# A change to a kernel

A Trainium2 kernel in raw Bass. Each change is traced through the code before it is run; then its result is given, and at the end why.

## The inputs

From the reference program:

~~~python
D_MODEL = 1024
BATCH = 1
SEQ = 2048
DEPTH = 1
HEAD_DIM = 64
ATTN_WIDTH = D_MODEL // 2
N_HEADS = ATTN_WIDTH // HEAD_DIM
N_KV_HEADS = 2
KV_GROUP = N_HEADS // N_KV_HEADS
KV_WIDTH = N_KV_HEADS * HEAD_DIM
WINDOW = 128
ATTN_BLOCK = 128
ROPE_THETA = 10000.0
NEG_INF = -1e30
LRU_WIDTH = D_MODEL - ATTN_WIDTH
LRU_BLOCKS = 8
LRU_BLOCK_DIM = LRU_WIDTH // LRU_BLOCKS
CONV_WIDTH = 4
LRU_C = 8.0
MIX_WIDTH = ATTN_WIDTH + LRU_WIDTH
IN_WIDTH = ATTN_WIDTH + 2 * KV_WIDTH + 2 * LRU_WIDTH
N_EXPERTS = 64
TOP_K = 8
N_GROUPS = 8
TOPK_GROUPS = 4
D_EXPERT = D_MODEL // 4
ROUTED_SCALE = 2.5
MOE_BLOCK = 128
ALPHA = (2.0 * DEPTH) ** 0.25
BETA = (8.0 * DEPTH) ** -0.25
NORM_EPS = 1e-5
kernel_name = "hymba_swa_rglru_moe_deepnorm"
_drawn_inputs = setup_inputs
def setup_inputs(seed: int = 0) -> dict:
    key = jax.random.key(seed)
    ks = jax.random.split(key, 32)
    L = DEPTH
    f32 = jnp.float32
    def nrm(k, shape, scale):
        return jax.random.normal(k, shape, f32) * scale
    u = jax.random.uniform(ks[8], (L, LRU_WIDTH), f32, minval=0.9, maxval=0.999)
    s = u ** (1.0 / LRU_C)
    lam = jnp.log(s) - jnp.log1p(-s)
    return {
        "x": nrm(ks[0], (BATCH, SEQ, D_MODEL), 1.0),
        "w_in": nrm(ks[1], (L, D_MODEL, IN_WIDTH), D_MODEL ** -0.5),
        "conv_w": nrm(ks[2], (L, CONV_WIDTH, LRU_WIDTH), CONV_WIDTH ** -0.5),
        "conv_b": nrm(ks[3], (L, LRU_WIDTH), 0.02),
        "w_rg": nrm(ks[4], (L, LRU_BLOCKS, LRU_BLOCK_DIM, LRU_BLOCK_DIM), LRU_BLOCK_DIM ** -0.5),
        "b_rg": nrm(ks[5], (L, LRU_WIDTH), 0.02),
        "w_ig": nrm(ks[6], (L, LRU_BLOCKS, LRU_BLOCK_DIM, LRU_BLOCK_DIM), LRU_BLOCK_DIM ** -0.5),
        "b_ig": nrm(ks[7], (L, LRU_WIDTH), 0.02),
        "lam": lam,
        "sinks": nrm(ks[9], (L, N_HEADS), 0.5),
        "g_attn": 1.0 + nrm(ks[10], (L, ATTN_WIDTH), 0.02),
        "g_lru": 1.0 + nrm(ks[11], (L, LRU_WIDTH), 0.02),
        "w_out": nrm(ks[12], (L, MIX_WIDTH, D_MODEL), MIX_WIDTH ** -0.5 * BETA),
        "ln1_g": 1.0 + nrm(ks[13], (L, D_MODEL), 0.02),
        "ln1_b": nrm(ks[14], (L, D_MODEL), 0.02),
        "w_router": nrm(ks[15], (L, D_MODEL, N_EXPERTS), D_MODEL ** -0.5),
        "e_bias": nrm(ks[16], (L, N_EXPERTS), 0.01),
        "w_gate": nrm(ks[17], (L, N_EXPERTS, D_MODEL, D_EXPERT), D_MODEL ** -0.5),
        "w_up": nrm(ks[18], (L, N_EXPERTS, D_MODEL, D_EXPERT), D_MODEL ** -0.5),
        "w_down": nrm(ks[19], (L, N_EXPERTS, D_EXPERT, D_MODEL), D_EXPERT ** -0.5 * BETA),
        "ws_gate": nrm(ks[20], (L, D_MODEL, D_EXPERT), D_MODEL ** -0.5),
        "ws_up": nrm(ks[21], (L, D_MODEL, D_EXPERT), D_MODEL ** -0.5),
        "ws_down": nrm(ks[22], (L, D_EXPERT, D_MODEL), D_EXPERT ** -0.5 * BETA),
        "ln2_g": 1.0 + nrm(ks[23], (L, D_MODEL), 0.02),
        "ln2_b": nrm(ks[24], (L, D_MODEL), 0.02),
    }
def setup_inputs(seed=0):
    import zlib
    import numpy as np
    out = dict(_drawn_inputs(seed))
    spreads = {}
    factors = {'b_rg': 4.924, 'b_ig': 4.215, 'sinks': 4.88, 'ln2_g': 2.912, 'ln2_b': 2.849}
    for name, (base, spread) in spreads.items():
        noise = np.random.default_rng([zlib.crc32(name.encode()), seed]).standard_normal(out[name].shape)
        drawn = base * np.exp(spread * noise) if base else spread * noise
        out[name] = __import__('jax').numpy.asarray(drawn.astype(out[name].dtype))
    for name, factor in factors.items():
        out[name] = (out[name] * factor).astype(out[name].dtype)
    return out
~~~

## The kernel

This version passes the check below. Parts that the changes do not touch are left out, as marked.

~~~python
from contextlib import ExitStack
import numpy as np
import concourse.bass as bass
from concourse import mybir
P = 128
D = 1024
SEQ = 2048
TILES = SEQ // P
KC = D // P
HD = 64
HEADS = 8
KVH = 2
# ... lines 13 to 21 left out
EXPERTS = 64
TOP_K = 8
EGROUPS = 8
EG_SIZE = EXPERTS // EGROUPS
TOPK_GROUPS = 4
FE = 256
ROUTED_SCALE = 2.5
BLOCKS = SEQ * TOP_K // P + EXPERTS
ROW_W = D + EXPERTS
ROWS = SEQ + P
ALPHA = 2.0 ** 0.25
EPS = 1e-5
NEG = -1e30
# ... lines 35 to 46 left out
AX = mybir.AxisListType
class Marks:
    def __init__(self, sem, per_turn, lead=0):
        self.sem, self.per_turn, self.lead = sem, per_turn, lead
    def wait(self, eng, turn, count):
        eng.wait_ge(self.sem, turn * self.per_turn + (count + self.lead))
def carry_wait(eng, passed):
    eng.sem_inc(passed, 1)
class Bank:
    def __init__(self, ctx, nc, name, shape, uses, sem, lead=0):
        self.tile = ctx.enter_context(nc.psum_tensor(name, shape, F))
        self.full = Marks(sem(name + "_full").sem, uses, lead)
        self.done = Marks(sem(name + "_done").sem, uses, lead)
# ... lines 60 to 67 left out
def bcast(ap, axis, n):
    pairs = [list(x) for x in ap.ap]
    pairs.insert(axis, [0, n])
    return bass.AP(tensor=ap.tensor, offset=ap.offset, ap=pairs)
def mixer(nc, passed, x, w_in, conv_w, conv_b, w_rg, b_rg, w_ig, b_ig, lam, sinks, g_attn, g_lru,
          ident_h, cos_h, sin_h, mask_h, maskf_h, mixed, ssa, ssl):
    spent = []
    with ExitStack() as ctx:
        def sb(name, shape, dt=F):
            return ctx.enter_context(nc.sbuf_tensor(name, shape, dt))
        def sem(name, per_turn=1):
            spent.append(nc.alloc_semaphore(name=name))
            return Marks(spent[-1], per_turn)
# ... lines 81 to 89 left out
        wr = sb("wr", [P, LC, P])
        wi = sb("wi", [P, LC, P])
        ident = sb("ident", [P, P])
# ... lines 93 to 95 left out
        low = sb("low", [P, P], I32)
# ... lines 97 to 100 left out
        sp = sb("sp", [P, 8, LC])
        nsink = sb("nsink", [P, HEADS])
        first = sb("first", [P, GROUPS])
# ... lines 104 to 111 left out
        V = sb("V", [P, GROUP + 1, P])
        S = sb("S", [P, HEADS, P])
# ... lines 114 to 117 left out
        mx, nm, ds, es, den, dtot, rden = (small[:, i, :] for i in range(7))
# ... lines 119 to 130 left out
        last = GROUP - 1
# ... lines 132 to 135 left out
        psT = [Bank(ctx, nc, f"psT{i}", [P, 8, P], 8, sem, GROUP // 2) for i in range(2)]
# ... lines 137 to 141 left out
        consts_in = sem("consts_in", 0)
# ... lines 143 to 165 left out
        ring = sem("ring", 2)
# ... lines 167 to 204 left out
            def load_x(t, g):
                b, u = T[f"x{t}"]
                b.wait_full(sp_, g, u)
                carry_wait(sp_, passed)
                with sp_.If(g < GROUPS - 1):
                    row = nc.s_assert_within(((g + 2) & (GROUPS - 1)) * GT + t * P, 0, SEQ - P,
                                             skip_runtime_bounds_check_because="the group's number is masked")
                    sp_.dma_start(xs[t][:], x[0, bass.ds(row, P), :]).then_inc(x_in[t].sem, 16)
                with sp_.Else():
                    sp_.nop()
# ... lines 215 to 666 left out
class Step:
    def __init__(self, turn, k):
        self.n, self.turn, self.slot = turn * 2 + k, turn + k // 2, k % 2
    def next(self):
        return Step(self.turn, 1) if self.slot == 0 else Step(self.turn, 2)
    def wait(self, eng, sem, behind=0, per=1, of=None):
        eng.wait_ge(sem, (self.n + 1 - behind) * per + ((of - per) if of else 0))
    def wait_two_behind(self, eng, sem):
        if not (isinstance(self.n, int) and self.n == 0):
            eng.wait_ge(sem, self.n - 1)
    def wait_slot(self, eng, sems, behind=0, per=1):
        eng.wait_ge(sems[self.slot], (self.turn + 1 - behind) * per)
def nothing(s):
    pass
def two_deep(eng, steps, head, tail):
# ... lines 682 to 689 left out
    for f in heads:
        f(Step(0, 0))
    with eng.Fori(0, steps // 2 - 1) as i:
        for k in range(2):
            both(Step(i, k + 1), Step(i, k))
    last = steps // 2 - 1
    both(Step(last, 1), Step(last, 0))
    for f in tails:
        f(Step(last, 1))
def loads_ahead(eng, steps, load, store, last_store=None):
    load(Step(0, 0))
    with eng.Fori(0, steps // 2 - 2) as i:
        for k in range(2):
            load(Step(i, k + 1))
            store(Step(i, k))
    turn = steps // 2 - 2
    load(Step(turn, 1))
# ... lines 707 to 713 stand in the diff
        def ps(name, shape):
            return ctx.enter_context(nc.psum_tensor(name, shape, F))
        def sem(name):
            return ctx.enter_context(nc.semaphore(name))
        wo = raw_gu[:].rearrange("p s k n -> p (s k n)").rearrange("p (k n) -> p k n", n=D)
        wo_hi = sb("wo_hi", [P, KC, D], FR)
        wo_lo = sb("wo_lo", [P, KC, D], FR)
        wr = sb("wrouter", [P, KC, EXPERTS])
        ident = sb("ident2", [P, P])
# ... lines 723 to 729 stand in the diff
        mT = [sb(f"mT{i}", [P, KC, P]) for i in range(2)]
# ... lines 731 to 767 stand in the diff
        mlo_s = sem("mlo_s")
# ... lines 769 to 823 stand in the diff
            nc.gpsimd.memset(nhalf[:], -0.5).then_inc(consts_set, 1)
# ... lines 825 to 841 stand in the diff
                act.dma_start(wr[:], w_router[0].rearrange("(k p) n -> p k n", p=P)).then_inc(consts_in, 16)
                act.dma_start(ident[:], ident_h).then_inc(consts_in, 16)
# ... lines 844 to 1009 stand in the diff
        def ps(name, shape):
            return ctx.enter_context(nc.psum_tensor(name, shape, F))
        def sem(name):
            return ctx.enter_context(nc.semaphore(name))
        BF = mybir.dt.bfloat16
        s_gu = sb("s_gu", [P, 2, KC, 2 * FE], FR)
        s_d = sb("s_d", [P, 2, FE // P, D], FR)
# ... lines 1017 to 1021 left out
        ident = sb("ident3", [P, P])
# ... lines 1023 to 1044 left out
        hT = [sb(f"hT4_{i}", [P, KC, P]) for i in range(2)]
# ... lines 1046 to 1054 left out
        OB = [sb(f"OB{i}", [P, TOP_K, BLOCKS], FR) for i in range(2)]
# ... lines 1056 to 1064 left out
        consts_in = sem("consts3_in")
# ... lines 1066 to 1098 left out
        def _(sp):
# ... lines 1100 to 1104 left out
            def load_h(n):
# ... lines 1106 to 1108 left out
                sp.dma_start(h[n % 2][:], htab[n * P:(n + 1) * P, 0:D]).then_inc(h_in[n % 2], 16)
            def store(n):
                sp.wait_ge(out_s, n + 1)
                sp.dma_start(acc[n * P:(n + 1) * P, :], out[n % 2][:]).then_inc(acc_out[n % 2], 16)
            load_hT(0)
            sp.dma_start(trif[:], tri_h[:, 0, :]).then_inc(consts_in, 16)
            sp.dma_start(token[:], token_h).then_inc(consts_in, 16)
            sp.dma_start(ident[:], ident_h).then_inc(consts_in, 16)
# ... lines 1117 to 1119 left out
            sp.dma_start(htab[SEQ:ROWS, :].rearrange("p (a b) -> p a b", b=EXPERTS),
                         bcast(zeros, 1, ROW_W // EXPERTS)).then_inc(pads_out, 16)
            sp.dma_start(acc[SEQ:ROWS, :].rearrange("p (a b) -> p a b", b=EXPERTS),
                         bcast(zeros, 1, D // EXPERTS)).then_inc(pads_out, 16)
            prefetch_first(sp)
            load_hT(2)
            load_hT(3)
            sp.wait_ge(shared_hi_s, PIECES)
            sp.wait_ge(shared_lo_s, PIECES)
            prefetch_second(sp)
            for n in range(TILES):
                store(n)
                if n + 2 < TILES:
                    load_h(n + 2)
                if n + 4 < TILES:
# ... lines 1135 to 1140 stand in the diff
            for n, (raw, hi, lo) in enumerate(gu_pieces + d_pieces):
                pool.wait_ge(shared_hi_s, n + 1)
                nc.gpsimd.tensor_tensor(lo, raw, hi, ALU.subtract).then_inc(shared_lo_s, 1)
            pool.wait_ge(shared_lo_s, PIECES)
        @block.scalar
        def _(act):
            act.dma_start(iota[:], bcast(iota_h, 0, P)).then_inc(late_in, 16)
            act.dma_start(blockno[:], blockno_h).then_inc(late_in, 16)
            act.dma_start(pad[:], pad_h).then_inc(late_in, 16)
            nc.scalar.activation(cumb[:], cum[:], ACT.Copy).then_inc(cast_s, 1)
            def high(n):
                act.wait_ge(hT_in[n % 2], 16 * (n // 2 + 1))
                if n >= 2:
                    act.wait_ge(gu_s, n - 1)
                nc.scalar.activation(hT_hi[n % 2][:], hT[n % 2][:], ACT.Copy).then_inc(hThi_s, 1)
# ... lines 1156 to 1160 left out
            def high_HT(n):
# ... lines 1162 to 1164 left out
                nc.scalar.activation(HT_hi[:], psH[:, 0:FE].rearrange("p (a b) -> p a b", a=2), ACT.Copy).then_inc(HThi_s, 1)
# ... lines 1166 to 1180 left out
        def _(dve):
            done = [0]
            def link(ins):
                done[0] += 1
                ins.then_inc(seq, 1)
                dve.wait_ge(seq, done[0])
            def low(n):
                dve.wait_ge(hThi_s, n + 1)
                nc.vector.tensor_tensor(hT_lo[n % 2][:], hT[n % 2][:], hT_hi[n % 2][:], ALU.subtract).then_inc(hTlo_s, 1)
# ... lines 1190 to 1377 left out
        def sb(name, shape, dt=F):
            return ctx.enter_context(nc.sbuf_tensor(name, shape, dt))
        def ps(name, shape):
            return ctx.enter_context(nc.psum_tensor(name, shape, F))
        def sem(name):
            return ctx.enter_context(nc.semaphore(name))
        HALF = KC // 2
# ... lines 1385 to 1388 left out
        ident = sb("ident5", [P, P])
# ... lines 1390 to 1398 left out
        gi = [sb(f"gi{i}", [P, 1], I32) for i in range(2)]
# ... lines 1400 to 1409 left out
        turned = [sem(f"turned{i}") for i in range(2)]
# ... lines 1411 to 1439 left out
            def next(self):
                return within((self.word >> NEXT_BIT) & (EXPERTS - 1), 0, EXPERTS - 1)
# ... lines 1442 to 1531 left out
            def high(src, dst, done):
                carry_wait(act, passed)
                nc.scalar.activation(dst, src, ACT.Copy).then_inc(done, 1)
# ... lines 1535 to 1587 left out
            def low(n, src, hi, dst):
                nc.vector.tensor_tensor(dst, src, hi, ALU.subtract).then_inc(dlo_s if n == 2 else gulo_s, 1)
# ... lines 1590 to 1731 left out
def final_norm(nc, passed, ln2_g, ln2_b, acc, out):
    PAIRS = TILES // 2
    with ExitStack() as ctx:
        def sb(name, shape, dt=F):
            return ctx.enter_context(nc.sbuf_tensor(name, shape, dt))
        def sem(name):
            return ctx.enter_context(nc.semaphore(name))
        gain = sb("gain6", [P, D])
        bias = sb("bias6", [P, D])
        nhalf = sb("nhalf6", [P, 1])
# ... lines 1742 to 1744 left out
        st = sb("st6", [P, 2, 6])
        mv = sb("mv6", [P, PAIRS, 2])
# ... lines 1747 to 1750 left out
        ve = sb("ve6", [P, TILES])
        rstd = sb("rstd6", [P, TILES])
        nmr = sb("nmr6", [P, TILES])
# ... lines 1754 to 1760 left out
        stat_s = sem("stat6_s")
# ... lines 1762 to 1767 left out
        zn_s = sem("zn6_s")
        zg_s = sem("zg6_s")
# ... lines 1770 to 1786 left out
            def link(ins):
                done[0] += 1
                ins.then_inc(small_s, 1)
                pool.wait_ge(small_s, done[0])
            def factors(t, mean, ready):
                link(nc.gpsimd.tensor_tensor(rstd[:, t:t + 1], ve[:, t:t + 1], nhalf[:], ALU.pow))
                nc.gpsimd.tensor_tensor(nmr[:, t:t + 1], mean, rstd[:, t:t + 1], ALU.mult).then_inc(ready, 1)
# ... lines 1794 to 1819 left out
        def _(act):
# ... lines 1821 to 1833 left out
            def normalise(t):
                act.wait_ge((even_s, odd_s)[t % 2], t // 2 + 1)
                nc.scalar.activation(o[:, t, :], z[:, t, :], ACT.Identity, scale=rstd[:, t:t + 1],
                                     bias=nmr[:, t:t + 1]).then_inc(zn_s, 1)
# ... lines 1838 to 1875 left out
def decoder_layer(nc, x, w_in, conv_w, conv_b, w_rg, b_rg, w_ig, b_ig, lam, sinks, g_attn, g_lru, w_out,
                  ln1_g, ln1_b, w_router, e_bias, w_gate, w_up, w_down, ws_gate, ws_up, ws_down, ln2_g, ln2_b,
                  ident_h, cos_h, sin_h, mask_h, maskf_h, before_h, tri_h, token_h, blockno_h, iota_h, pad_h, out):
    mixed = nc.dram_tensor("mixed", [TILES, P, KC, P], F).ap()
    htab = nc.dram_tensor("htab", [ROWS, ROW_W], F).ap()
    hT_d = nc.dram_tensor("hT_d", [TILES, P, KC, P], F).ap()
    acc = nc.dram_tensor("acc", [ROWS, D], F).ap()
    with ExitStack() as ctx:
        def sb(name, shape, dt=F):
            return ctx.enter_context(nc.sbuf_tensor(name, shape, dt))
        ssa = sb("ssa", [P, TILES])
        ssl = sb("ssl", [P, TILES])
        idx = sb("idx", [P, WORDS], I32)
        table = sb("table", [1, WORDS + W_SLOTS + EXPERTS], I32)
        n_turns = sb("n_turns", [1, 1], I32)
        passed = ctx.enter_context(nc.semaphore("passed"))
        spent = mixer(nc, passed, x, w_in, conv_w, conv_b, w_rg, b_rg, w_ig, b_ig, lam, sinks, g_attn, g_lru,
              ident_h, cos_h, sin_h, mask_h, maskf_h, mixed, ssa, ssl)
        raw_gu = sb("raw_gu", [P, W_SLOTS, KC, 2 * FE])
        raw_d = sb("raw_d", [P, W_SLOTS, FE // P, D])
        loaded = [ctx.enter_context(nc.semaphore(n)) for n in ("gate_in", "up_in", "down_in")]
# ... lines 1897 to 1902 stand in the diff
            load_expert(eng, w_gate, w_up, w_down, 0, 0, raw_gu, raw_d, loaded)
        def prefetch_second(eng):
            for sm in loaded:
                eng.wait_ge(sm, 16)
            load_expert(eng, w_gate, w_up, w_down, 1, 1, raw_gu, raw_d, loaded)
        with ExitStack() as routing:
            def sbr(name, shape):
                return routing.enter_context(nc.sbuf_tensor(name, shape, F))
            mask = sbr("mask", [P, TILES, EXPERTS])
            cum = sbr("cum", [P, TILES + 1, EXPERTS])
            dpf = sbr("dpf", [P, TILES, TOP_K])
# ... lines 1914 to 1922 stand in the diff
    f = np.float32
    inv = (10000.0 ** (-np.arange(0, HD, 2) / HD)).astype(f)
    ang = np.arange(SEQ, dtype=f)[:, None] * inv[None, :]
    i = np.arange(P)
    low = i[None, :] <= i[:, None]
    g = np.arange(EGROUPS)
    return {
        "ident_h": np.eye(P, dtype=f),
        "cos_h": np.cos(ang),
        "sin_h": np.sin(ang),
        "mask_h": low.astype(np.int32),
        "maskf_h": np.stack([low.T, ~low.T], 1).astype(f),
# ... lines 1935 to 1941 left out
_INS = ["x", "w_in", "conv_w", "conv_b", "w_rg", "b_rg", "w_ig", "b_ig", "lam", "sinks", "g_attn", "g_lru", "w_out",
        "ln1_g", "ln1_b", "w_router", "e_bias", "w_gate", "w_up", "w_down", "ws_gate", "ws_up", "ws_down",
        "ln2_g", "ln2_b"]
_OUTS = [((1, SEQ, D), "float32")]
def kernel(**inputs):
# ... lines 1947 to 1953 left out
    for name in _INS + list(consts):
        a = _np.ascontiguousarray(inputs[name] if name in inputs else consts[name])
        arrays[f"in_{name}_dram"] = a
        args.append(nc.dram_tensor(f"in_{name}_dram", a.shape, _mybir.dt.from_np(a.dtype), kind="ExternalInput").ap())
    for i, (shape, dtype) in enumerate(_OUTS):
        dt = _mybir.dt.from_np(_np.dtype(dtype))
        args.append(nc.dram_tensor(f"out_{i}_dram", shape, dt, kind="ExternalOutput").ap())
# ... lines 1961 to 1964 left out
~~~

## The check

Each version is built for the chip and then run in the instruction-level simulator with its race detector on. The run must end, and the outputs must be finite and agree with the reference within bounds. A version can fail by a data race, a semaphore race, a deadlock, NaN or inf, wrong values, a read of memory that it has not written, or a refusal by the build. The simulator fills memory that was never written with NaN and refuses most reads of bytes that still belong to an earlier tile.

## Change 1, to the kernel above

~~~diff
--- before.py
+++ after.py
@@ -707,7 +707,9 @@
     for n in range(4):
         (store if n < 2 or last_store is None else last_store)(Step(turn, n))
 def output_and_route(nc, passed, x, w_out, ln1_g, ln1_b, w_router, e_bias, ident_h, before_h, mixed, ssa, ssl,
-                     htab, hT_d, mask, cum, raw_gu, prefetch, row_out, hT_out, spent):
+                     htab, hT_d, mask, cum, raw_gu, prefetch, row_out, hT_out, wt_out, spent):
+    HALF = KC // 2
+    routes = [(t, 2) for t in range(0, TILES - 2, 2)] + [(TILES - 2, 1), (TILES - 1, 1)]
     with ExitStack() as ctx:
         def sb(name, shape, dt=F):
             return ctx.enter_context(nc.sbuf_tensor(name, shape, dt))
@@ -723,7 +725,7 @@
         before = sb("before", [P, EGROUPS, EGROUPS])
         gain = sb("gain1", [P, D])
         bias = sb("bias1", [P, D])
-        ebias = sb("ebias", [P, EXPERTS])
+        ebias = sb("ebias", [P, 2, EXPERTS])
         rms = sb("rms", [P, 2, TILES])
         eps = sb("eps2", [P, 1])
         nhalf = sb("nhalf2", [P, 1])
@@ -731,37 +733,34 @@
         xt = [sb(f"xt{i}", [P, D]) for i in range(2)]
         mT_hi = [sb(f"mT_hi{i}", [P, KC, P], FR) for i in range(2)]
         mT_lo = [sb(f"mT_lo{i}", [P, KC, P], FR) for i in range(2)]
-        xa = sb("xa", [P, D])
         z = sb("z", [P, D])
-        zn = sb("zn", [P, D])
-        row = [sb(f"row{i}", [P, ROW_W]) for i in range(2)]
+        h = [sb(f"h2_{i}", [P, D]) for i in range(2)]
         hT = [sb(f"hT{i}", [P, KC, P]) for i in range(2)]
         st = sb("st", [P, 2, 6])
         mv = sb("mv", [P, 2])
         ve = sb("ve", [P, 1])
         rstd = sb("rstd", [P, 1])
-        nmr = sb("nmr", [P, 1])
-        sc = sb("sc", [P, EXPERTS])
-        sel = sb("sel", [P, EXPERTS])
-        g8 = sb("g8", [P, EGROUPS, 8])
-        gs = sb("gs", [P, EGROUPS])
-        c1 = sb("c1", [P, EGROUPS, EGROUPS])
-        c2 = sb("c2", [P, EGROUPS, EGROUPS])
-        grank = sb("grank", [P, EGROUPS])
-        gm = sb("gm", [P, EGROUPS])
-        gneg = sb("gneg", [P, EGROUPS])
-        msel = sb("msel", [P, EXPERTS])
-        rep = sb("rep", [P, EXPERTS])
-        top = sb("top", [P, 8])
-        wts = sb("wts", [P, EXPERTS])
-        wsum = sb("wsum", [P, 1])
-        wrec = sb("wrec", [P, 1])
+        sc = [sb(f"sc{i}", [P, 2, EXPERTS]) for i in range(2)]
+        sel = sb("sel", [P, 2 * EGROUPS, 2, EG_SIZE])
+        pairs = sb("pairs", [P, 2 * EGROUPS, EG_SIZE // 2, EG_SIZE])
+        gs = sb("gs", [P, 2, EGROUPS])
+        c1 = sb("c1", [P, 2, EGROUPS, EGROUPS])
+        c2 = sb("c2", [P, 2, EGROUPS, EGROUPS])
+        grank = sb("grank", [P, 2 * EGROUPS])
+        gneg = sb("gneg", [P, 2 * EGROUPS])
+        msel = sb("msel", [P, 2, EXPERTS])
+        rep = sb("rep", [P, 2, EXPERTS])
+        top = sb("top", [P, 2, 8])
+        wts = sb("wts", [P, 2, EXPERTS])
+        wsum = sb("wsum", [P, 2])
+        wrec = sb("wrec", [P, 2])
+        wrow = [sb(f"wrow{i}", [P, 2, EXPERTS]) for i in range(2)]
         psA = ps("psA", [P, 2, 512])
         psL = ps("psL", [P, 2, 512])
         psT = ps("psT_2", [P, KC, P])
         psR = ps("psR", [P, 512])
         consts_in = sem("consts2_in")
-        wo_in = [sem(f"wo_in{i}") for i in range(KC // 2)]
+        wo_in = [sem(f"wo_in{i}") for i in range(HALF)]
         wohi_s = sem("wohi_s")
         wolo_s = sem("wolo_s")
         mhi_s = sem("mhi_s")
@@ -769,55 +768,71 @@
         consts_set = sem("consts2_set")
         mixed_in = [sem(f"mixed_in{i}") for i in range(2)]
         xt_in = [sem(f"xt_in{i}") for i in range(2)]
-        proj_s = sem("proj_s")
+        projA_s = sem("projA_s")
+        projL_s = sem("projL_s")
         xa_s = sem("xa_s")
-        z_s = sem("z_s")
+        z1_s = sem("z1_s")
+        z2_s = sem("z2_s")
         stat_s = sem("stat_s")
-        pool_s = sem("pool_s")
-        nmr_s = sem("nmr_s")
-        zn_s = sem("zn_s")
+        ve_s = sem("ve_s")
+        rstd_s = sem("rstd_s")
+        zg_s = sem("zg_s")
         h_s = sem("h_s")
         hTps_s = sem("hTps_s")
         hT_s = sem("hT_s")
         logit_s = sem("logit_s")
         sc_s = sem("sc_s")
-        topk_s = sem("topk_s")
-        w_s = sem("w_s")
-        z1_s = sem("z1_s")
-        zg_s = sem("zg_s")
+        chain_s = sem("chain_s")
         wt_s = sem("wt_s")
-        TOPK_STEPS = 15
+        used_s = sem("used_s")
         block = ctx.enter_context(nc.Block())
         @block.sync
         def _(sp):
-            def load_wo(h):
-                sp.dma_start(wo[:, 2 * h:2 * h + 2, :],
-                             w_out[0, 2 * h * P:(2 * h + 2) * P, :].rearrange("(k p) n -> p k n", p=P)).then_inc(wo_in[h], 16)
+            def load_wo(q):
+                sp.dma_start(wo[:, 2 * q:2 * q + 2, :],
+                             w_out[0, 2 * q * P:(2 * q + 2) * P, :].rearrange("(k p) n -> p k n", p=P)).then_inc(wo_in[q], 16)
+            def load_mixed(n):
+                if n >= 2:
+                    sp.wait_ge(mlo_s, n - 1)
+                sp.dma_start(mT[n % 2][:], mixed[n]).then_inc(mixed_in[n % 2], 16)
+            def load_x(n):
+                if n >= 2:
+                    sp.wait_ge(z1_s, n - 1)
+                sp.dma_start(xt[n % 2][:], x[0, n * P:(n + 1) * P, :]).then_inc(xt_in[n % 2], 16)
+            def store_h(n):
+                sp.wait_ge(h_s, n + 1)
+                sp.dma_start(htab[n * P:(n + 1) * P, 0:D], h[n % 2][:]).then_inc(row_out[n % 2], 16)
+            def store_hT(n):
+                sp.wait_ge(hT_s, n + 1)
+                sp.dma_start(hT_d[n], hT[n % 2][:]).then_inc(hT_out[n % 2], 16)
+            def store_weights(r):
+                t, w = routes[r]
+                sp.wait_ge(wt_s, r + 1)
+                sp.dma_start(htab[t * P:(t + w) * P, D:ROW_W].rearrange("(t p) e -> p t e", p=P),
+                             wrow[r % 2][:, 0:w, :]).then_inc(wt_out[r % 2], 16)
             load_wo(0)
-            sp.dma_start(mT[0][:], mixed[0]).then_inc(mixed_in[0], 16)
-            for h in range(1, KC // 2):
-                load_wo(h)
-            sp.dma_start(xt[0][:], x[0, 0:P, :]).then_inc(xt_in[0], 16)
-            sp.dma_start(mT[1][:], mixed[1]).then_inc(mixed_in[1], 16)
-            sp.dma_start(xt[1][:], x[0, P:2 * P, :]).then_inc(xt_in[1], 16)
-            def stores(s):
-                s.wait(sp, w_s)
-                carry_wait(sp, passed)
-                sp.dma_start(htab[bass.ds(s.n * P, P), :], row[s.slot][:]).then_inc(row_out[s.slot], 16)
-                s.wait(sp, hT_s)
-                carry_wait(sp, passed)
-                sp.dma_start(hT_d[bass.ds(s.n, 1)].rearrange("a p k t -> p (a k) t"),
-                             hT[s.slot][:]).then_inc(hT_out[s.slot], 16)
-            def loads(s):
-                s.wait(sp, mlo_s)
-                carry_wait(sp, passed)
-                sp.dma_start(mT[s.slot][:], mixed[bass.ds(s.n + 2, 1)].rearrange("a p k t -> p (a k) t")).then_inc(mixed_in[s.slot], 16)
-                s.wait(sp, xa_s)
-                carry_wait(sp, passed)
-                sp.dma_start(xt[s.slot][:], x[0, bass.ds((s.n + 2) * P, P), :]).then_inc(xt_in[s.slot], 16)
+            load_mixed(0)
+            for q in range(1, HALF):
+                load_wo(q)
+            load_x(0)
+            load_mixed(1)
+            load_x(1)
             sp.wait_ge(wolo_s, KC)
             prefetch(sp)
-            loads_ahead(sp, TILES, loads, stores)
+            load_mixed(2)
+            for n in range(TILES + 1):
+                if n:
+                    store_h(n - 1)
+                if n + 3 < TILES:
+                    load_mixed(n + 3)
+                if n + 2 < TILES:
+                    load_x(n + 2)
+                if n:
+                    store_hT(n - 1)
+                if n % 2 == 0 and n >= 4:
+                    store_weights(n // 2 - 2)
+            for r in range(len(routes) - 2, len(routes)):
+                store_weights(r)
         @block.gpsimd
         def _(pool):
             nc.gpsimd.memset(eps[:], EPS).then_inc(consts_set, 1)
@@ -825,17 +840,15 @@
             nc.gpsimd.memset(cum[:, 0, :], 0.0).then_inc(consts_set, 1)
             pool.wait_ge(consts_set, 3)
             nc.clear_and_free_semaphores(spent)
-            def rsqrt(s):
-                s.wait(pool, stat_s, per=3)
-                carry_wait(pool, passed)
-                nc.gpsimd.tensor_scalar(ve[:], mv[:, 1:2], EPS, None, ALU.add).then_inc(pool_s, 1)
-                pool.wait_ge(pool_s, 2 * s.n + 1)
-                nc.gpsimd.tensor_tensor(rstd[:], ve[:], nhalf[:], ALU.pow).then_inc(pool_s, 1)
-            def low(s):
-                s.wait(pool, mhi_s)
-                carry_wait(pool, passed)
-                nc.gpsimd.tensor_tensor(mT_lo[s.slot][:], mT[s.slot][:], mT_hi[s.slot][:], ALU.subtract).then_inc(mlo_s, 1)
-            two_deep(pool, TILES, low, rsqrt)
+            for n in range(TILES):
+                pool.wait_ge(stat_s, 3 * n + 3)
+                if n:
+                    pool.wait_ge(rstd_s, n)
+                nc.gpsimd.tensor_scalar(ve[:], mv[:, 1:2], EPS, None, ALU.add).then_inc(ve_s, 1)
+                pool.wait_ge(ve_s, n + 1)
+                if n:
+                    pool.wait_ge(h_s, n)
+                nc.gpsimd.tensor_tensor(rstd[:], ve[:], nhalf[:], ALU.pow).then_inc(rstd_s, 1)
         @block.scalar
         def _(act):
             with nc.allow_non_contiguous_dma("small constants"):
@@ -844,166 +857,223 @@
                 act.dma_start(before[:], bcast(before_h, 0, P)).then_inc(consts_in, 16)
                 act.dma_start(gain[:], bcast(ln1_g[0], 0, P)).then_inc(consts_in, 16)
                 act.dma_start(bias[:], bcast(ln1_b[0], 0, P)).then_inc(consts_in, 16)
-                act.dma_start(ebias[:], bcast(e_bias[0], 0, P)).then_inc(consts_in, 16)
+                act.dma_start(ebias[:], bcast(bcast(e_bias[0], 0, 2), 0, P)).then_inc(consts_in, 16)
             act.wait_ge(consts_set, 3)
             nc.scalar.activation(rms[:, 0, :], ssa, ACT.Sqrt, scale=1.0 / ATT, bias=eps[:]).then_inc(consts_set, 1)
             nc.scalar.activation(rms[:, 1, :], ssl, ACT.Sqrt, scale=1.0 / LRU, bias=eps[:]).then_inc(consts_set, 1)
-            def high(s):
-                s.wait_slot(act, mixed_in, per=16)
-                if not isinstance(s.n, int) or s.n >= 2:
-                    act.wait_ge(proj_s, (s.n - 1) * 2)
-                nc.scalar.activation(mT_hi[s.slot][:], mT[s.slot][:], ACT.Copy).then_inc(mhi_s, 1)
+            def high(n):
+                act.wait_ge(mixed_in[n % 2], 16 * (n // 2 + 1))
+                if n >= 2:
+                    act.wait_ge(projL_s, n - 1)
+                nc.scalar.activation(mT_hi[n % 2][:], mT[n % 2][:], ACT.Copy).then_inc(mhi_s, 1)
+            def scale_x(n):
+                act.wait_ge(xt_in[n % 2], 16 * (n // 2 + 1))
+                nc.scalar.activation(xt[n % 2][:], xt[n % 2][:], ACT.Copy, scale=ALPHA).then_inc(xa_s, 1)
+            def turned(n):
+                act.wait_ge(hTps_s, n + 1)
+                if n >= 2:
+                    act.wait_ge(hT_out[n % 2], 16 * (n // 2))
+                nc.scalar.activation(hT[n % 2][:], psT[:], ACT.Copy).then_inc(hT_s, 1)
+            def scores(n):
+                r = min(n // 2, TILES // 2 - 1) if n < TILES - 1 else len(routes) - 1
+                act.wait_ge(logit_s, n + 1)
+                if r >= 2:
+                    act.wait_ge(used_s, r - 1)
+                nc.scalar.activation(sc[r % 2][:, n - routes[r][0], :], psR[:, 0:EXPERTS], ACT.Sigmoid).then_inc(sc_s, 1)
             for c in range(KC):
                 act.wait_ge(wo_in[c // 2], 16)
                 nc.scalar.activation(wo_hi[:, c, :], wo[:, c, :], ACT.Copy).then_inc(wohi_s, 1)
                 if c == 0:
-                    high(Step(0, 0))
-            def head(s):
-                if not (isinstance(s.n, int) and s.n == TILES - 1):
-                    high(s.next())
-                s.wait_slot(act, xt_in, per=16)
-                s.wait(act, z1_s, behind=1)
-                nc.scalar.activation(xa[:], xt[s.slot][:], ACT.Copy, scale=ALPHA).then_inc(xa_s, 1)
-            def normalise(s):
-                s.wait(act, nmr_s)
-                nc.scalar.activation(zn[:], z[:], ACT.Identity, scale=rstd[:], bias=nmr[:]).then_inc(zn_s, 1)
-            def turned(s):
-                s.wait(act, hTps_s)
-                act.wait_ge(hT_out[s.slot], 16 * s.turn)
-                nc.scalar.activation(hT[s.slot][:], psT[:], ACT.Copy).then_inc(hT_s, 1)
-            def scores(s):
-                s.wait(act, logit_s)
-                s.wait(act, w_s, behind=1)
-                nc.scalar.activation(sc[:], psR[:, 0:EXPERTS], ACT.Sigmoid).then_inc(sc_s, 1)
-            two_deep(act, TILES, (head, nothing, normalise), (turned, scores))
+                    high(0)
+            scale_x(0)
+            for n in range(TILES + 1):
+                if n + 1 < TILES:
+                    high(n + 1)
+                    scale_x(n + 1)
+                if n:
+                    turned(n - 1)
+                    scores(n - 1)
         @block.vector
         def _(dve):
+            done = [0]
+            def link(ins):
+                done[0] += 1
+                ins.then_inc(chain_s, 1)
+                dve.wait_ge(chain_s, done[0])
+            def low(n):
+                dve.wait_ge(mhi_s, n + 1)
+                nc.vector.tensor_tensor(mT_lo[n % 2][:], mT[n % 2][:], mT_hi[n % 2][:], ALU.subtract).then_inc(mlo_s, 1)
+            def add_attention(n):
+                dve.wait_ge(projA_s, n + 1)
+                dve.wait_ge(xa_s, n + 1)
+                if n:
+                    dve.wait_ge(h_s, n)
+                nc.vector.scalar_tensor_tensor(out=z[:], in0=psA[:].rearrange("p a b -> p (a b)"), scalar=rms[:, 0, n:n + 1],
+                                               in1=xt[n % 2][:], op0=ALU.mult, op1=ALU.add).then_inc(z1_s, 1)
+            def add_lru(n):
+                dve.wait_ge(z1_s, n + 1)
+                dve.wait_ge(projL_s, n + 1)
+                nc.vector.scalar_tensor_tensor(out=z[:], in0=psL[:].rearrange("p a b -> p (a b)"), scalar=rms[:, 1, n:n + 1],
+                                               in1=z[:], op0=ALU.mult, op1=ALU.add).then_inc(z2_s, 1)
+            def statistics(n):
+                dve.wait_ge(z2_s, n + 1)
+                for hf in range(2):
+                    nc.vector.bn_stats(st[:, hf, :], z[:, hf * 512:(hf + 1) * 512]).then_inc(stat_s, 1)
+                dve.wait_ge(stat_s, 3 * n + 2)
+                if n:
+                    dve.wait_ge(ve_s, n)
+                nc.vector.bn_aggr(mv[:], st[:].rearrange("p a b -> p (a b)")).then_inc(stat_s, 1)
+            def centre(n):
+                dve.wait_ge(stat_s, 3 * n + 3)
+                nc.vector.scalar_tensor_tensor(out=z[:], in0=z[:], scalar=mv[:, 0:1], in1=gain[:],
+                                               op0=ALU.subtract, op1=ALU.mult).then_inc(zg_s, 1)
+            def norm(n):
+                dve.wait_ge(zg_s, n + 1)
+                dve.wait_ge(rstd_s, n + 1)
+                if n >= 2:
+                    dve.wait_ge(row_out[n % 2], 16 * (n // 2))
+                    dve.wait_ge(hTps_s, n - 1)
+                nc.vector.scalar_tensor_tensor(out=h[n % 2][:], in0=z[:], scalar=rstd[:], in1=bias[:],
+                                               op0=ALU.mult, op1=ALU.add).then_inc(h_s, 1)
+            def group_scores(r):
+                t, w = routes[r]
+                G = w * EGROUPS
+                dve.wait_ge(sc_s, t + w)
+                s = sc[r % 2][:, 0:w, :].rearrange("p t (g e) -> p (t g) e", g=EGROUPS)
+                b = ebias[:, 0:w, :].rearrange("p t (g e) -> p (t g) e", g=EGROUPS)
+                link(nc.vector.tensor_tensor(sel[:, 0:G, :, :], bcast(s, 2, 2), bcast(b, 2, 2), ALU.add))
+                first = sel[:, 0:G, 0, :]
+                partner = bass.AP(tensor=first.tensor, offset=first.offset + 1,
+                                  ap=[list(first.ap[0]), [2 * EG_SIZE, G], [1, EG_SIZE // 2], [1, EG_SIZE]])
+                link(nc.vector.tensor_tensor(pairs[:, 0:G, :, :], bcast(first, 2, EG_SIZE // 2), partner, ALU.add))
+                link(nc.vector.tensor_reduce(gs[:, 0:w, :].rearrange("p t g -> p (t g)"),
+                                             pairs[:, 0:G, :, :].rearrange("p g s e -> p g (s e)"), AX.X, ALU.max))
+            def group_order(r):
+                w = routes[r][1]
+                gj = bcast(gs[:, 0:w, :], 2, EGROUPS)
+                gi = bcast(gs[:, 0:w, :], 3, EGROUPS)
+                link(nc.vector.tensor_tensor(c2[:, 0:w], gj, gi, ALU.is_equal))
+                link(nc.vector.tensor_tensor(c2[:, 0:w], c2[:, 0:w], bcast(before[:], 1, w), ALU.mult))
+                link(nc.vector.tensor_tensor(c1[:, 0:w], gj, gi, ALU.is_gt))
+                link(nc.vector.tensor_tensor(c1[:, 0:w], c1[:, 0:w], c2[:, 0:w], ALU.add))
+            def allowed(r):
+                w = routes[r][1]
+                G = w * EGROUPS
+                link(nc.vector.tensor_reduce(grank[:, 0:G], c1[:, 0:w].rearrange("p t i j -> p (t i) j"), AX.X, ALU.add))
+                link(nc.vector.tensor_scalar(gneg[:, 0:G], grank[:, 0:G], float(TOPK_GROUPS), NEG, ALU.is_ge, ALU.mult))
+                link(nc.vector.tensor_tensor(msel[:, 0:w, :].rearrange("p t (g e) -> p (t g) e", g=EGROUPS),
+                                             sel[:, 0:G, 0, :], bcast(gneg[:, 0:G], 2, EG_SIZE), ALU.add))
+                for i in range(w):
+                    last = nc.vector.max(top[:, i, :], msel[:, i, :])
+                link(last)
+                for i in range(w):
+                    last = nc.vector.match_replace(out=rep[:, i, :], in_to_replace=top[:, i, :], in_values=msel[:, i, :],
+                                                   imm_value=4 * NEG)
+                link(last)
+            def weights(r):
+                t, w = routes[r]
+                link(nc.vector.tensor_tensor(mask[:, t:t + w, :], rep[:, 0:w, :], msel[:, 0:w, :], ALU.not_equal))
+                for i in range(w):
+                    link(nc.vector.tensor_tensor(cum[:, t + i + 1, :], cum[:, t + i, :], mask[:, t + i, :], ALU.add))
+                nc.vector.tensor_tensor(wts[:, 0:w, :], sc[r % 2][:, 0:w, :], mask[:, t:t + w, :], ALU.mult).then_inc(used_s, 1)
+                dve.wait_ge(used_s, r + 1)
+                link(nc.vector.tensor_reduce(wsum[:, 0:w], wts[:, 0:w, :], AX.X, ALU.add))
+                link(nc.vector.reciprocal(wrec[:, 0:w], wsum[:, 0:w]))
+                if r >= 2:
+                    dve.wait_ge(wt_out[r % 2], 16 * (r // 2))
+                nc.vector.scalar_tensor_tensor(out=wrow[r % 2][:, 0:w, :], in0=wts[:, 0:w, :], scalar=ROUTED_SCALE,
+                                               in1=bcast(wrec[:, 0:w], 2, EXPERTS), op0=ALU.mult, op1=ALU.mult).then_inc(wt_s, 1)
             dve.wait_ge(consts_set, 5)
             nc.vector.reciprocal(rms[:], rms[:]).then_inc(consts_set, 1)
             dve.wait_ge(consts_set, 6)
             for c in range(KC):
                 dve.wait_ge(wohi_s, c + 1)
                 nc.vector.tensor_tensor(wo_lo[:, c, :], wo[:, c, :], wo_hi[:, c, :], ALU.subtract).then_inc(wolo_s, 1)
+                if c == 1:
+                    low(0)
             dve.wait_ge(consts_in, 16 * 6)
-            def head(s):
-                s.wait(dve, proj_s, per=2, behind=0, of=1)
-                s.wait(dve, xa_s)
-                s.wait(dve, zn_s, behind=1)
-                nc.vector.scalar_tensor_tensor(out=z[:], in0=psA[:].rearrange("p a b -> p (a b)"),
-                                               scalar=rms[:, 0, bass.ds(s.n, 1)], in1=xa[:],
-                                               op0=ALU.mult, op1=ALU.add).then_inc(z1_s, 1)
-                s.wait(dve, z1_s)
-                s.wait(dve, proj_s, per=2)
-                nc.vector.scalar_tensor_tensor(out=z[:], in0=psL[:].rearrange("p a b -> p (a b)"),
-                                               scalar=rms[:, 1, bass.ds(s.n, 1)], in1=z[:],
-                                               op0=ALU.mult, op1=ALU.add).then_inc(z_s, 1)
-                s.wait(dve, z_s)
-                for h in range(2):
-                    nc.vector.bn_stats(st[:, h, :], z[:, h * 512:(h + 1) * 512]).then_inc(stat_s, 1)
-                dve.wait_ge(stat_s, 3 * s.n + 2)
-                carry_wait(dve, passed)
-                nc.vector.bn_aggr(mv[:], st[:].rearrange("p a b -> p (a b)")).then_inc(stat_s, 1)
-            def factors(s):
-                s.wait(dve, pool_s, per=2)
-                s.wait(dve, stat_s, per=3)
-                nc.vector.scalar_tensor_tensor(out=nmr[:], in0=mv[:, 0:1], scalar=-1.0, in1=rstd[:],
-                                               op0=ALU.mult, op1=ALU.mult).then_inc(nmr_s, 1)
-            def gain_bias(s):
-                s.wait(dve, zn_s)
-                dve.wait_ge(row_out[s.slot], 16 * s.turn)
-                nc.vector.tensor_tensor(row[s.slot][:, 0:D], zn[:], gain[:], ALU.mult).then_inc(zg_s, 1)
-                s.wait(dve, zg_s)
-                nc.vector.tensor_tensor(row[s.slot][:, 0:D], row[s.slot][:, 0:D], bias[:], ALU.add).then_inc(h_s, 1)
-            def chain(s, done):
-                def link(ins):
-                    nonlocal done
-                    done += 1
-                    ins.then_inc(topk_s, 1)
-                    dve.wait_ge(topk_s, s.n * TOPK_STEPS + done)
-                    return done
-                return link
-            def group_best(s):
-                link = chain(s, 0)
-                s.wait(dve, sc_s)
-                link(nc.vector.tensor_tensor(sel[:], sc[:], ebias[:], ALU.add))
-                carry_wait(dve, passed)
-                for e in range(EGROUPS):
-                    last = nc.vector.max(g8[:, e, :], sel[:, e * EG_SIZE:(e + 1) * EG_SIZE])
-                link(last)
-            def group_order(s):
-                link = chain(s, 2)
-                link(nc.vector.tensor_tensor(gs[:], g8[:, :, 0], g8[:, :, 1], ALU.add))
-                gj = bcast(gs[:], 1, EGROUPS)
-                gi = bcast(gs[:], 2, EGROUPS)
-                link(nc.vector.tensor_tensor(c2[:], gj, gi, ALU.is_equal))
-                link(nc.vector.tensor_tensor(c2[:], c2[:], before[:], ALU.mult))
-                link(nc.vector.tensor_tensor(c1[:], gj, gi, ALU.is_gt))
-                link(nc.vector.tensor_tensor(c1[:], c1[:], c2[:], ALU.add))
-            def choose(s):
-                link = chain(s, 7)
-                link(nc.vector.tensor_reduce(grank[:], c1[:], AX.X, ALU.add))
-                link(nc.vector.tensor_scalar(gm[:], grank[:], float(TOPK_GROUPS), None, ALU.is_lt))
-                link(nc.vector.tensor_scalar(gneg[:], gm[:], -NEG, NEG, ALU.mult, ALU.add))
-                link(nc.vector.tensor_tensor(msel[:].rearrange("p (g e) -> p g e", g=EGROUPS),
-                                             sel[:].rearrange("p (g e) -> p g e", g=EGROUPS),
-                                             bcast(gm[:], 2, EG_SIZE), ALU.mult))
-                link(nc.vector.tensor_tensor(msel[:].rearrange("p (g e) -> p g e", g=EGROUPS),
-                                             msel[:].rearrange("p (g e) -> p g e", g=EGROUPS),
-                                             bcast(gneg[:], 2, EG_SIZE), ALU.add))
-                carry_wait(dve, passed)
-                link(nc.vector.max(top[:], msel[:]))
-                carry_wait(dve, passed)
-                link(nc.vector.match_replace(out=rep[:], in_to_replace=top[:], in_values=msel[:], imm_value=4 * NEG))
-                m = mask[:, bass.ds(s.n, 1), :].rearrange("p a e -> p (a e)")
-                assert link(nc.vector.tensor_tensor(m, rep[:], msel[:], ALU.not_equal)) == TOPK_STEPS
-                nc.vector.tensor_tensor(cum[:, bass.ds(s.n + 1, 1), :].rearrange("p a e -> p (a e)"),
-                                        cum[:, bass.ds(s.n, 1), :].rearrange("p a e -> p (a e)"), m, ALU.add).then_inc(wt_s, 1)
-                nc.vector.tensor_tensor(wts[:], sc[:], m, ALU.mult).then_inc(wt_s, 1)
-                dve.wait_ge(wt_s, 4 * s.n + 2)
-                nc.vector.tensor_reduce(wsum[:], wts[:], AX.X, ALU.add).then_inc(wt_s, 1)
-                dve.wait_ge(wt_s, 4 * s.n + 3)
-                nc.vector.reciprocal(wrec[:], wsum[:]).then_inc(wt_s, 1)
-                dve.wait_ge(wt_s, 4 * s.n + 4)
-                nc.vector.tensor_scalar(row[s.slot][:, D:ROW_W], wts[:], wrec[:], ROUTED_SCALE,
-                                        ALU.mult, ALU.mult).then_inc(w_s, 1)
-            two_deep(dve, TILES, (head, factors, gain_bias), (group_best, group_order, choose))
+            low(1)
+            add_attention(0)
+            for n in range(1, TILES + 1):
+                r = (n - 3) // 2
+                add_lru(n - 1)
+                statistics(n - 1)
+                centre(n - 1)
+                if n >= 3:
+                    (group_scores if n % 2 else allowed)(r)
+                norm(n - 1)
+                if n + 1 < TILES:
+                    low(n + 1)
+                if n < TILES:
+                    add_attention(n)
+                if n >= 3:
+                    (group_order if n % 2 else weights)(r)
+            for r in range(len(routes) - 2, len(routes)):
+                group_scores(r)
+                group_order(r)
+                allowed(r)
+                weights(r)
         @block.tensor
         def _(pe):
-            def head(s):
-                s.wait(pe, mhi_s)
-                s.wait(pe, z1_s, behind=1)
-                pe.wait_ge(wolo_s, KC // 2)
-                half(s, psA, 0, 0)
-                half(s, psA, 0, 1).then_inc(proj_s, 1)
-                s.wait(pe, z_s, behind=1)
-                pe.wait_ge(wolo_s, KC)
-                half(s, psL, 4, 0)
-            def half(s, acc, k0, h):
-                for n, (left, right) in enumerate(((mT_hi, wo_hi), (mT_hi, wo_lo), (mT_lo, wo_hi))):
-                    if n == 2 and k0 == 0 and h == 0:
-                        s.wait(pe, mlo_s)
-                    for k in range(4):
-                        m = nc.tensor.matmul(acc[:, h, :], left[s.slot][:, k0 + k, :], right[:, k0 + k, h * 512:(h + 1) * 512],
-                                             start=(n == 0 and k == 0), stop=(n == 2 and k == 3))
+            passes = ((mT_hi, wo_hi), (mT_hi, wo_lo), (mT_lo, wo_hi))
+            def half(n, acc, k0, hf):
+                for part, (left, right) in enumerate(passes):
+                    for k in range(k0, k0 + HALF):
+                        m = nc.tensor.matmul(acc[:, hf, :], left[n % 2][:, k, :], right[:, k, hf * 512:(hf + 1) * 512],
+                                             start=(part == 0 and k == k0), stop=(part == 2 and k == k0 + HALF - 1))
                 return m
-            def last_half(s):
-                half(s, psL, 4, 1).then_inc(proj_s, 1)
-            def turn(s):
+            def attention(n):
+                pe.wait_ge(mlo_s, n + 1)
+                pe.wait_ge(z1_s, n)
+                half(n, psA, 0, 0)
+                half(n, psA, 0, 1).then_inc(projA_s, 1)
+            def lru(n, hf):
+                if hf == 0:
+                    pe.wait_ge(z2_s, n)
+                m = half(n, psL, HALF, hf)
+                if hf == 1:
+                    m.then_inc(projL_s, 1)
+            def first_tile():
+                pe.wait_ge(mhi_s, 1)
+                for part, (left, right) in enumerate(passes):
+                    for k in range(KC):
+                        acc, k0 = (psA, 0) if k < HALF else (psL, HALF)
+                        if part < 2:
+                            pe.wait_ge((wohi_s, wolo_s)[part], k + 1)
+                        else:
+                            pe.wait_ge(mlo_s, 1)
+                        for hf in range(2):
+                            m = nc.tensor.matmul(acc[:, hf, :], left[0][:, k, :], right[:, k, hf * 512:(hf + 1) * 512],
+                                                 start=(part == 0 and k == k0), stop=(part == 2 and k == k0 + HALF - 1))
+                        if part == 2 and k == HALF - 1:
+                            m.then_inc(projA_s, 1)
+                m.then_inc(projL_s, 1)
+            def turn(n):
                 pe.wait_ge(consts_in, 16 * 6)
-                s.wait(pe, h_s)
-                s.wait(pe, hT_s, behind=1)
+                pe.wait_ge(h_s, n + 1)
+                if n:
+                    pe.wait_ge(hT_s, n)
                 for k in range(KC):
-                    m = nc.tensor.transpose(psT[:, k, :], row[s.slot][:, k * P:(k + 1) * P], ident[:])
+                    m = nc.tensor.transpose(psT[:, k, :], h[n % 2][:, k * P:(k + 1) * P], ident[:])
                 m.then_inc(hTps_s, 1)
-            def route(s):
-                s.wait(pe, hT_s)
-                s.wait(pe, sc_s, behind=1)
+            def route(n):
+                pe.wait_ge(hT_s, n + 1)
+                if n:
+                    pe.wait_ge(sc_s, n)
                 for k in range(KC):
-                    m = nc.tensor.matmul(psR[:, 0:EXPERTS], hT[s.slot][:, k, :], wr[:, k, :], start=(k == 0), stop=(k == KC - 1))
+                    m = nc.tensor.matmul(psR[:, 0:EXPERTS], hT[n % 2][:, k, :], wr[:, k, :], start=(k == 0), stop=(k == KC - 1))
                 m.then_inc(logit_s, 1)
-            two_deep(pe, TILES, (head, last_half), (turn, route))
+            first_tile()
+            for n in range(1, TILES):
+                attention(n)
+                lru(n, 0)
+                turn(n - 1)
+                lru(n, 1)
+                route(n - 1)
+            turn(TILES - 1)
+            route(TILES - 1)
 def place_and_share(nc, ident_h, tri_h, token_h, blockno_h, iota_h, pad_h, mask, cum, dpf, dbf, tv, table, n_turns, idx,
-                    shared_in, raw_gu, raw_d, htab, hT_d, acc, prefetch_first, prefetch_second, row_out, hT_out):
+                    shared_in, raw_gu, raw_d, htab, hT_d, acc, prefetch_first, prefetch_second, row_out, hT_out, wt_out):
     with ExitStack() as ctx:
         def sb(name, shape, dt=F):
             return ctx.enter_context(nc.sbuf_tensor(name, shape, dt))
@@ -1135,6 +1205,7 @@
                     load_hT(n + 4)
             for k in range(2):
                 sp.wait_ge(acc_out[k], 16 * TILES // 2)
+                sp.wait_ge(wt_out[k], 16 * (5 - k))
             sp.wait_ge(pads_out, 32)
         @block.gpsimd
         def _(pool):
@@ -1897,6 +1968,7 @@
         shared_in = ctx.enter_context(nc.semaphore("shared_in"))
         row_out = [ctx.enter_context(nc.semaphore(f"row_out{i}")) for i in range(2)]
         hT_out = [ctx.enter_context(nc.semaphore(f"hT_out{i}")) for i in range(2)]
+        wt_out = [ctx.enter_context(nc.semaphore(f"wt_out{i}")) for i in range(2)]
         def prefetch_shared(eng):
             load_expert(eng, *(w.unsqueeze(1) for w in (ws_gate, ws_up, ws_down)), 0, 1, raw_gu, raw_d, [shared_in] * 3)
         def prefetch_first(eng):
@@ -1914,9 +1986,9 @@
             dbf = sbr("dbf", [P, TILES, TOP_K])
             tv = sbr("tv", [P, TILES, TOP_K])
             output_and_route(nc, passed, x, w_out, ln1_g, ln1_b, w_router, e_bias, ident_h, before_h, mixed,
-                             ssa[:], ssl[:], htab, hT_d, mask, cum, raw_gu, prefetch_shared, row_out, hT_out, spent)
+                             ssa[:], ssl[:], htab, hT_d, mask, cum, raw_gu, prefetch_shared, row_out, hT_out, wt_out, spent)
             place_and_share(nc, ident_h, tri_h, token_h, blockno_h, iota_h, pad_h, mask, cum, dpf, dbf, tv, table, n_turns, idx,
-                            shared_in, raw_gu, raw_d, htab, hT_d, acc, prefetch_first, prefetch_second, row_out, hT_out)
+                            shared_in, raw_gu, raw_d, htab, hT_d, acc, prefetch_first, prefetch_second, row_out, hT_out, wt_out)
         experts(nc, passed, w_gate, w_up, w_down, ident_h, htab, acc, table, n_turns, idx, raw_gu, raw_d, loaded)
         final_norm(nc, passed, ln2_g, ln2_b, acc, out)
 def shape_constants():
~~~

### Trace

1. Hunks in order.
   - The signature gains `wt_out`, and `HALF` and `routes` appear.
   - Buffers: `ebias` is doubled; `xa`, `zn`, `row`, `nmr`, `g8` and `gm` go; `h`, `pairs`, two `sc`, two `wrow` and paired routing tiles come.
   - Semaphores are renamed.
   - Sync is unrolled, and its stores split into h, hT and weights.
   - Pool keeps only ve/rstd.
   - ACT scales `xt` in place.
   - Vector takes `low`, the normalisation and paired routing.
   - PE gets `first_tile` and an unrolled pipeline.
   - `place_and_share` waits on `wt_out`, which is allocated in `decoder_layer`.

2. Routes. `range(0, 14, 2)` gives 7 pairs (t=0..12), then (14,1) and (15,1), so r=0..8. In `scores`, n=13 gives r=6, n=14 gives min(7,7)=7, n=15 gives 8. The column `n - routes[r][0]` is 0 or 1 for pairs and 0 for the singles, so every `sc` column read has been written. The guard `used_s >= r-1` for r=8 is 7, meaning routes 0..6 have used their scores, including the previous holder of `sc[0]`. Indexing closes.

3. Does `pairs` find the sum of the two best? `sel` holds each group's eight scores twice, 16 words. `partner` starts at +1 with steps [16,G],[1,4],[1,8], so shift s pairs e with e+1+s modulo 8. Shifts 1 to 4 cover all 28 pairs, and the furthest word in a group is 11 of 16. For G=16 the last word is 251 of 256. The maximum equals best plus second best, ties included, and one fp32 add is commutative. The bytes are written by the preceding linked add.

4. Group choice. `gj` varies on the last axis and `gi` on the one before; `before` is broadcast over w. `grank` therefore counts groups ahead of i. `is_ge` 4 times NEG gives -0 or -1e30, and adding it to `sel` keeps allowed scores and sinks the others to finite -1e30. `match_replace` uses -4e30, so `not_equal` marks the eight chosen. Weights are sc·mask·2.5/sum. All operands are fp32 in SBUF with at most three free dims, and three only in `tensor_tensor`, which is legal for Vector.

5. Normalisation. `centre` gives (z-mean)·gain, and `norm` gives that times rstd plus bias: the same function as before. `bn_aggr` waits `stat_s` 3n+2 and, for `mv`, `ve_s` n. `centre(n-1)`'s read of `mv` is closed by the earlier `norm` wait on `zg_s`. Pool waits 3n+3, then `rstd_s` n for ve and `h_s` n for rstd. For n=0 the conditional waits vanish and nothing earlier exists. Closed.

6. Same-engine reuse of `wts` and `wrec`: the final `scalar_tensor_tensor` of route r increments only `wt_s`, which Vector does not wait on before route r+1. Could the next multiply overwrite `wts` too soon? The Trainium skill's VectorE page describes the pipeline emptying before a next op, while warning that this does not make read-after-write safe. Here the later write comes after `add_lru(n-1)`, whose `z2_s` is waited on by `statistics`. The passing code relied on a later Vector op's increment covering earlier ones, with `link(last)` after eight `max` calls. In the tail, `group_scores` supplies linked waits. Closed.

7. PE and PSUM. `first_tile` opens four groups, one per 512-column bank of psA and psL, each with one start at its k0 in part 0, so no start clears another open group (the Trainium skill's PSUM page gives the zero region as one bank). `projA_s` follows part 2, k=3, hf=1; `projL_s` follows k=7. It waits `wohi_s`, then `wolo_s` to k+1, then `mlo_s` 1. Later tiles: `attention(n)` waits `z1_s` n, `lru(n,0)` waits `z2_s` n, `turn` waits `hT_s` n, `route` waits `sc_s` n. Each is the last reader's semaphore. psA, psL, psT and psR take 2+2+2+1=7 banks. `high(n)` waits `projL_s` n-1, so mT_hi and, transitively, mT_lo are free.

8. Deadlock, first trips. ACT loop 0 does `high(1)`, `scale_x(1)`. Vector `low(1)` raises `mlo_s` to 2; `add_attention(0)` raises `z1_s` to 1. That releases sync's `load_mixed(3)` and `load_x(2)`. PE goes on to `attention(1)` and `lru(1,0)`. Vector loop 1 writes h(0), `turn(0)` proceeds, and ACT loop 1 turns it.

9. Deadlock, middle: Vector n=9, r=3 waits `sc_s` 8, needing scores(7), in ACT loop 8 after `high(9)` and `scale_x(9)`. Those need `projL_s` 8 and load_x(9), issued by sync n=7 after `z1_s` 8. route(7) is in PE iteration 8, needing h(7), written in Vector loop 8. scores(6) needs `used_s` 2, from weights(1), at Vector n=6. All earlier, so no cycle.

10. Deadlock, last: Vector n=15 and 16 handle r=6, then r=7 waits `sc_s` 15 and r=8 waits 16. scores(15) needs `used_s` 7, reached at n=16. Sync stores r=0..6 inside the loop (n=4..16), then 7 and 8. No cycle.

11. DMA counts. `wrow[0]` serves r=0,2,4,6,8 for 80; `wrow[1]` serves four for 64; `16 * (5 - k)` matches. Reuse at r=8 waits 64. `row_out` and `hT_out` keep eight transfers per slot, so their totals are unchanged. `norm` waits `row_out` and `hTps_s` n-1 before refilling h. `load_x(n)` waits the last reader of `xt`, `z1_s`. Each per-slot semaphore has at most one transfer in flight at each wait. The weight store's DRAM view is [P,w,64] on both sides.

12. End of phase: the stores of routes 7 and 8 read `wrow` while the next phase begins, and `wt_out` is waited on only at that phase's end. Could a tensor there be written over `wrow` before the read lands? Summing the new list puts `wrow` near byte 137,600 of the phase's region. The next phase's tensor list, and the early waits on `row_out` and `hT_out`, are mostly left out, so neither an overlap nor its absence can be shown. In DRAM the weights are next read after that phase, so that side is closed. This remains a possible race, not a demonstrated one.

13. Space. Dropping `xa`, `zn` and the wider rows saves about as much as `pairs`, `sc` and `wrow` add. Growth is not a concern.

14. Weighing: waits, counts, routing arithmetic and PSUM groups all close on printed lines. The riskiest new access is the tail read of `wrow`, closed for slot reuse and DRAM by `sp.wait_ge(wt_out[k], 16 * (5 - k))` but not visibly for SBUF reuse. With nothing certain against it, the forecast is a pass, with a data race as the chief alternative.

Verdict before the run: it passes the check (chance of passing: 66 in 100).

### Result

The version passed the check. It also gave the right result on a Trainium2 chip.

## Why change 1 passed

A near version failed with a data race:

~~~text
RaceCondition: Single-core race (core 0)
WRITE(htab) without proper synchronization with prior op WRITE(htab) that updates wt_out0 to 64, but this WRITE only waited on wt_out0 >= 48. Both are SDMA packets (numbered per (queue, engine) ring, over the whole run, in the order their producers registered them): prior is packets on HWDGE queue of SP (qSPDynamicHW) engines 0,1,2,3,4,5,6,7,8,9,10,11,12,13,14,15 (#148 on engine 0); current is packets on HWDGE queue of SP (qSPDynamicHW) engines 0,1,2,3,4,5,6,7,8,9,10,11,12,13,14,15 (#149 on engine 0): same ring (engine 0), but no packet from #148 up to (not including) #149 carries DMB or WB, a [cut]
[cut]
~~~

From that version to this one:

~~~diff
--- before.py
+++ after.py
@@ -832,5 +832,5 @@
                 if n % 2 == 0 and n >= 4:
                     store_weights(n // 2 - 2)
-            for r in range(len(routes) - 3, len(routes)):
+            for r in range(len(routes) - 2, len(routes)):
                 store_weights(r)
         @block.gpsimd
~~~

The easiest break is that weight stores are issued in two places. In the sync loop, `if n % 2 == 0 and n >= 4: store_weights(n // 2 - 2)` with n = 4 to 16 stores routes 0 to 6. `for r in range(len(routes) - 2, len(routes))` adds 7 and 8. With nine routes, each stores exactly once, to its own rows of `htab`.

The near version began the tail at `len(routes) - 3`, so route 6 was stored twice to the same rows. Routes 0, 2, 4 and 6 bring `wt_out0` to 64, matching the message's prior write. The repeat's knowledge is likely that of `dve.wait_ge(wt_out[r % 2], 16 * (r // 2))` for r = 6, which is 48, passed on by `wt_s`. Nothing waits for 64 before the second write; being on one ring does not order them, as the message says and the Trainium skill's DMA page also states.

The repeat would also have spoiled the counts (not run). Route 8 refills `wrow[0]` after waiting for only 64, and `16 * (5 - k)` for slot 0, 80, counts five stores where six would exist. In the passing version slot 0 serves 0, 2, 4, 6 and 8, giving exactly 80.

The trace in hindsight. The forecast was right. Step 10 decided it: "Sync stores r=0..6 inside the loop (n=4..16), then 7 and 8", and step 11 matched the counts, 80 and 64. Neither step asked whether a route could be stored twice, which the near version did.

Step 13 is false in "saves about as much as `pairs`, `sc` and `wrow` add": dropping `xa`, `zn` and the row tails frees 4096 + 4096 + 512 = 8704 bytes per partition, against 2048 + 768 + 1024 = 3840.

Step 12 rested on left-out lines, both for reuse of `wrow` bytes and for where the weights are next read. The pass shows the simulator's detector found no race there, and the separate chip run gave the right result.

Step 14 names the wrong wait for slot reuse: `dve.wait_ge(wt_out[r % 2], 16 * (r // 2))` guards each refill of `wrow`, while the quoted `sp.wait_ge(wt_out[k], 16 * (5 - k))` comes only after the last refill, late in the next phase.

To carry over. When a pipelined loop of stores is split into a loop and a tail, list the indices each part issues and check that every one appears exactly once, then recount each slot's completion total against its final wait.
